# A change to a kernel

A Trainium2 kernel in raw Bass. Each change is traced through the code before it is run; then its result is given, and at the end why.

## The inputs

From the reference program:

~~~python
D_MODEL = 1024
BATCH = 1
SEQ = 256
DEPTH = 2
CHUNK = 64
MEM_LEN = 256
Q_BLOCK = 128
RMS_EPS = 1e-6
NEG_INF = -1e30
FOX_HEAD_DIM = 64
FOX_HEADS = (D_MODEL // 2) // FOX_HEAD_DIM
DIFF_QK_DIM = 64
DIFF_V_DIM = 2 * DIFF_QK_DIM
DIFF_HEADS = (D_MODEL // 2) // DIFF_V_DIM
ATTN_IN_WIDTH = 3 * FOX_HEADS * FOX_HEAD_DIM + FOX_HEADS + DIFF_HEADS * (4 * DIFF_QK_DIM + DIFF_V_DIM)
MLSTM_HEADS = 4
MLSTM_V_DIM = D_MODEL // MLSTM_HEADS
MLSTM_QK_DIM = MLSTM_V_DIM // 2
MLSTM_CONV = 4
MLSTM_IN_WIDTH = 2 * MLSTM_HEADS * MLSTM_QK_DIM + 2 * MLSTM_HEADS * MLSTM_V_DIM + 2 * MLSTM_HEADS
XATTN_HEADS = 4
XATTN_HEAD_DIM = D_MODEL // XATTN_HEADS
D_FF = 256 * math.ceil(8 * D_MODEL / 3 / 256)
FFN_CONV = 3
N_EVEN = (DEPTH + 1) // 2
N_ODD = DEPTH // 2
GRID_W = 64
CTX_LEN = 256
ROPE_BASE = 10000.0
EPS = 1e-6
MLA_HEADS = 8
MLA_NOPE = 64
MLA_ROPE = 32
MLA_QK = MLA_NOPE + MLA_ROPE
MLA_V = 64
MLA_Q_RANK = 384
MLA_KV_RANK = 256
GQA_HEADS = 8
GQA_KV_HEADS = 2
def setup_inputs(seed=0):
    out = dict(first_inputs(seed))
    for name, value in second_inputs(seed + 1).items():
        if name != "x":
            out[name + "_2"] = value
    return out
def setup_inputs(seed=0):
    import zlib
    import numpy as np
    out = dict(_drawn_inputs(seed))
    spreads = {}
    factors = {'mix_norm': 2.738,
     'xattn_norm': 8.0,
     'mem_norm': 8.0,
     'ffn_norm': 3.289,
     'diff_lk1': 8.0,
     'diff_lq2': 8.0,
     'diff_subln': 5.982,
     'mlstm_b_i': 64.0,
     'mlstm_head_norm': 8.0,
     'ffn_conv_b': 3.367,
     'final_norm': 2.994,
     'ctx_2': 3.317,
     'b_mod_2': 4.074,
     'g_norm1_2': 8.0,
     'g_norm2_2': 6.572,
     'g_cq_2': 8.0,
     'g_ckv_2': 8.0,
     'g_qn_mla_2': 8.0,
     'g_kn_mla_2': 8.0,
     'g_qn_gqa_2': 8.0,
     'g_kn_gqa_2': 8.0,
     'conv_b_2': 8.0}
    for name, (base, spread) in spreads.items():
        noise = np.random.default_rng([zlib.crc32(name.encode()), seed]).standard_normal(out[name].shape)
        drawn = base * np.exp(spread * noise) if base else spread * noise
        out[name] = __import__('jax').numpy.asarray(drawn.astype(out[name].dtype))
    for name, factor in factors.items():
        out[name] = (out[name] * factor).astype(out[name].dtype)
    return out
~~~

## The kernel

This version passes the check below. Parts that the changes do not touch are left out, as marked.

~~~python
from contextlib import ExitStack
import numpy as np
import concourse.bass as bass
from concourse import mybir
F32 = mybir.dt.float32
ALU = mybir.AluOpType
ACT = mybir.ActivationFunctionType
AX_X = mybir.AxisListType.X
P = 128
D = 1024
DK = D // P
T = 256
# ... lines 13 to 33 left out
    st.append(("foxin", cut(down_tiles(w, DK, range(8)) + down_tiles(w, DK, range(8), col=1544)
                            + wide_tiles(w, DK, 1024) + wide_tiles(w, DK, 2568))))
    st.append(("memv0", [wide_tiles(kv1, DK, D)]))
# ... lines 37 to 143 left out
    def tick(self, sem, *label):
        self.value[sem] = self.value.get(sem, 0) + 1
        assert label not in self.found, label
        self.found[label] = (sem, self.value[sem], 0)
        if self.open is not None:
            self.open.append(label)
        return self.handles[sem], 1
# ... lines 151 to 155 left out
    def of(self, *label, turn=0, back=0):
        if self.known is None:
            return self.handles["tensor_done"], 1
        sem, value, per_turn = self.known[label]
        return self.handles[sem], value + (turn - back) * per_turn if per_turn else value
# ... lines 161 to 166 left out
        self.before = dict(self.c.value)
# ... lines 168 to 180 left out
def two_blocks(nc, x_in, mem_in, ctx_in, c_in, small_in, weights_in, mod_in, out, known):
# ... lines 182 to 186 left out
    with ExitStack() as ctx:
# ... lines 188 to 195 left out
        tick, of = C.tick, C.of
        TD, SD, VD, GD = "tensor_done", "scalar_done", "vector_done", "gpsimd_done"
# ... lines 198 to 200 left out
        XN = sb("XN", [P, DK, 2 * T])
        SQ = sb("SQ", [P, DK, 2 * T])
# ... lines 203 to 216 left out
        PS = ctx.enter_context(nc.psum_tensor("PS", [P, 8, 512], F32))
# ... lines 218 to 224 left out
        MEMN = [area(10240, DK, T), XN[:, :, T:2 * T]]
        KM = [area(0, DK, T), X[:, :, T:2 * T]]
        VM = [area(2048, DK, T), SQ[:, :, T:2 * T]]
# ... lines 228 to 232 left out
        H = area(0, FM, 512)
# ... lines 234 to 251 left out
        QG = area(10240, 4, 512)
        KG = area(12288, 512)
        VG = area(12800, 4, P)
        FR = area(13312, 4, 512)
        OM = area(15360, 4, 512)
        OQ = area(17408, 4, 512)
        OF = SQ[:, 0:4, :]
        CQ = area(15360, 3, 512)
        CKV = area(16896, 2, 512)
        AB = spare[0][:, 0:2, :].rearrange("p r (l e) -> p r l e", l=2)
        Y = area(0, 8, 512)
        GT = PR
# ... lines 264 to 278 left out
        def claim(pe, bank):
            for label in lent.pop(bank, []):
                pe.wait_ge(*of(*label))
        def lend(bank, *labels):
            lent[bank] = list(labels)
        class Stream:
            slab, tile = 0, 0
        def next_tiles(pe, n=1):
            g, t = Stream.slab, Stream.tile
            if g == 0 and t == 0:
                pe.wait_ge(sems["landed_first"], 16)
            elif g == 0 and t == DK:
                pe.wait_ge(sems["landed_second"], 16)
            elif t == 0 or (g == 0 and t == 2 * DK):
                pe.wait_ge(sems[f"landed{g % 2}"], 16 * (g // 2 + 1))
            assert t + n <= len(table[g][1])
            Stream.tile += n
            return slots[g % 2][:, t * P:(t + n) * P]
        def used(mm):
            if Stream.tile == len(table[Stream.slab][1]):
                mm.then_inc(*tick(TD, "slab", Stream.slab))
# ... lines 300 to 302 left out
        def finish(mm, *label):
            s = used(mm)
            if s:
                C.found[label] = C.found[s]
            else:
                mm.then_inc(*tick(TD, *label))
        def tensor_norm(pe, s, units, first=0, end=None):
            for u, un in list(enumerate(units))[first:end]:
                bank = 6 + u % 2
                claim(pe, bank)
                last = len(un["pieces"]) - 1
                pieces = [0, last] if last else [0]
                chunks_of = lambda j: un["pieces"][j][2][:1] if j == 0 and last > 1 else un["pieces"][j][2]
                n = sum(len(chunks_of(j)) for j in pieces)
                i = 0
                for j in pieces:
                    chunks = chunks_of(j)
                    pe.wait_ge(*(of(s, "folded", u) if j == 0 and last > 1 else of(s, "sq", u, j)))
                    for chunk in chunks:
                        mm = pe.matmul(PS[0:un["parts"], bank, 0:un["n"]], un["ones"], chunk,
                                       start=i == 0, stop=i == n - 1)
                        i += 1
                mm.then_inc(*tick(TD, s, "ms", u))
                lend(bank, (s, "w", u))
        def scalar_square(act, s, units, u, j):
# ... lines 328 to 330 left out
            act.activation(sq, src, ACT.Square).then_inc(*tick(SD, s, "sq", u, j))
        def scalar_root(act, s, units, u):
# ... lines 333 to 336 left out
            act.activation(RT[0:un["parts"], u % 2, 0:un["n"]], un["pieces"][0][2][0], ACT.Sqrt)\
                .then_inc(*tick(SD, s, "rt", u))
        def scalar_shifts(act, s, units, u):
            for j, (o, _, _, shift, _) in enumerate(units[u]["outs"]):
                if shift is not None:
                    act.wait_ge(*of(s, "scaled", u, j))
                    act.activation(o, o, ACT.Identity, bias=shift).then_inc(*tick(SD, s, "out", u, j))
        def scalar_norm(act, s, units, after=()):
# ... lines 345 to 373 left out
        def vector_norm(dve, s, units, outs=True):
# ... lines 375 to 403 left out
        def norm_x(s, src, dst, gain, ready, segs, shift=None, scale=1.0, span=None):
# ... lines 405 to 412 left out
            return [dict(pieces=pieces, parts=P, ones=ones, n=n, scale=1.0 / D, eps="plain", outs=outs,
                         ready=ready, ring=2)]
        def tensor_linear(pe, s, jobs, j0=0):
            for j, job in enumerate(jobs, j0):
                claim(pe, job["bank"])
                last = len(job["groups"]) - 1
                for i, (o, terms) in enumerate(job["groups"]):
                    for k, (lhs, rhs, label) in enumerate(terms):
# ... lines 421 to 435 left out
                        mm = pe.matmul(o, l, r, start=k == 0, stop=k == len(terms) - 1,
                                       skip_group_check=True)
# ... lines 438 to 461 left out
                    op(eng).then_inc(*tick(sem, s, "read", j, r))
# ... lines 463 to 514 left out
        LATE = {u: [] for u in range(12)}
# ... lines 516 to 643 left out
        def scalar_up_seven(act, s, segs):
            n, _, centre = conv_spec(s[0], segs)
            h = n // 2
            if s[0] == "a":
                act.wait_ge(sems["loaded_c"], 16 * (int(s[1]) + 1))
                act.activation(MODC, MODC, ACT.Silu).then_inc(*tick(SD, s, "silu_c"))
            def body(i, turn, m):
# ... lines 651 to 661 left out
                for half in (1, 0):
                    if half == 0 and not start:
                        act.wait_ge(*w_of(s, "c12", i, turn))
                    act.activation(hb[:, half, :], src[half], ACT.Identity, bias=conv_col(s, m - 1, half, 3),
                                   scale=conv_col(s, m - 1, half, centre))\
                        .then_inc(*w_tick(s, SD, f"bias{half}", i, turn))
                if turn is not None or i < FM:
# ... lines 669 to 671 left out
                    act.activation(P1C[:, 0:h], PS[:, i % 2, 0:h], ACT.Copy).then_inc(*w_tick(s, SD, "p1_copied", i, turn))
                act.wait_ge(*w_of(s, "conv", i, turn))
                act.activation(hb[:, 0, :], hb[:, 0, :], ACT.Gelu_apprx_tanh if s[0] == "a" else ACT.Silu)\
                    .then_inc(*w_tick(s, SD, "act", i, turn))
# ... lines 676 to 756 left out
        def gpsimd_up_seven(pool, s, n, early=None):
# ... lines 758 to 769 left out
            def body(i, turn, m):
# ... lines 771 to 778 left out
                dst = H[:, m - 1, 0:n] if turn is None else H[:, bass.ds(m - 1, 1), 0:n]
                pool.tensor_tensor(dst, hb[:, 0, :], hb[:, 1, :], ALU.mult).then_inc(*w_tick(s, GD, "h", i, turn))
# ... lines 781 to 816 left out
        def tensor_down_seven(pe, s, pairs, n):
# ... lines 818 to 821 left out
            for p in range(pairs):
# ... lines 823 to 855 left out
                product("p3", a12, lambda k: b[1][1][:, k, :]).then_inc(*tick(TD, "slab", Stream.slab))
# ... lines 857 to 947 left out
        def tensor_attention(pe, s, units, ready=(), midway=None):
            for label in ready:
                pe.wait_ge(*of(*label))
            def scores(u):
                un = units[u]
                bank = SBANK + u % 3
                claim(pe, bank)
                for label in un.get("ready", []):
                    pe.wait_ge(*of(*label))
                if un["kind"] == "mlstm":
                    claim(pe, 7)
                    for c0, c1, lhs, rhs, a, z in un["decay"]:
                        mm = pe.matmul(PS[:, 7, c0:c1], lhs, rhs, start=a, stop=z, skip_group_check=True)
                    lend(7, (s, "decay", u))
                for c0, c1, lhs, rhs, a, z in un["scores"]:
                    mm = pe.matmul(PS[:, bank, c0:c1], lhs, rhs, start=a, stop=z, skip_group_check=True)
                mm.then_inc(*tick(TD, s, "scores", u))
                lend(bank, (s, "scores_read", u))
            def turn(u):
                un = units[u]
                bank = TBANK + u % 2
                claim(pe, bank)
# ... lines 970 to 973 left out
                lend(bank, (s, "probs_t", u))
            def values(u):
                un = units[u]
                bank = OBANK + un["out"] % 2
                if un["out_first"]:
                    claim(pe, bank)
                pe.wait_ge(*of(s, "probs_t", u))
                for r0, r1, c0, c1, v, t0, a, z in un["values"]:
                    mm = pe.matmul(PS[r0:r1, bank, c0:c1], v, PTR[:, u % 2, t0:t0 + c1 - c0],
                                   start=a, stop=z, skip_group_check=True)
                mm.then_inc(*tick(TD, s, "values", u))
                if un["out_last"]:
                    lend(bank, (s, "out", un["out"]))
# ... lines 987 to 995 left out
        def scalar_attention(act, s, units, midway=None):
            def exps(u):
# ... lines 998 to 1000 left out
                if un["kind"] == "mlstm":
                    for i, (c0, c1, _) in enumerate(un["rows"]):
                        op = act.activation(pr[:, c0:c1], pr[:, c0:c1], ACT.Exp, bias=un["bias"][i])
                    op.then_inc(*tick(SD, s, "exp", u))
# ... lines 1005 to 1012 left out
                op.then_inc(*tick(SD, s, "exp", u))
                if src is not pr:
                    C.found[(s, "scores_read", u)] = C.found[(s, "exp", u)]
            def output(u):
                un = units[u]
                if un["out_last"]:
                    act.wait_ge(*of(s, "values", u))
                    act.activation(un["dst"], un["src"](PS[:, OBANK + un["out"] % 2, :]), ACT.Copy)\
                        .then_inc(*tick(SD, s, "out", un["out"]))
# ... lines 1022 to 1094 left out
                if u >= LAG:
                    copy_t(u - LAG)
        def gpsimd_attention(pool, s, units):
            for u, un in enumerate(units):
                pool.wait_ge(*of(s, "rec2" if un["kind"] == "minus_lambda" else "rec", u))
                for i, (c0, c1, _) in enumerate(un["rows"]):
                    pr = PR[:, u % RING, c0:c1]
# ... lines 1102 to 1108 stand in the diff
                un = units[u]
                for i in range(2):
                    claim(pe, 2 * (u % 2) + i)
                for i, c0, c1, lhs, rhs, a, z in un["scores"]:
                    mm = pe.matmul(PS[:, 2 * (u % 2) + i, c0:c1], lhs, rhs, start=a, stop=z, skip_group_check=True)
                mm.then_inc(*tick(TD, s, "scores", u))
                for i in range(2):
                    lend(2 * (u % 2) + i, (s, "exp" if un["rows"][0][2] is None else "min", u))
            def turn(u):
                un = units[u]
                for i in (1, 0):
                    claim(pe, 4 + i)
                    pe.wait_ge(*of(s, "probs", u, i))
                    for a, b in un["blocks"]:
                        mm = pe.transpose(PS[:, 4 + i, b:b + P], PR[:, 2 * (u % 2) + i, a:a + P], ident)
                    mm.then_inc(*tick(TD, s, "turned", u, i))
# ... lines 1125 to 1131 stand in the diff
                    pe.wait_ge(*of(s, "probs_t", u, i))
                for i, r0, r1, c0, c1, v, t0, a, z in un["values"]:
                    mm = pe.matmul(PS[r0:r1, bank, c0:c1], v, PT[u % 2][:, i, t0:t0 + c1 - c0], start=a, stop=z,
                                   skip_group_check=True)
                mm.then_inc(*tick(TD, s, "values", u))
                if un["out_last"]:
                    lend(bank, (s, "out", un["out"]))
            for u in range(len(units) + 4):
                if u < len(units):
                    scores(u)
                if u == 1 and early:
                    early(pe)
# ... lines 1144 to 1149 stand in the diff
        def scalar_pairs(act, s, units, early=()):
            def exps(u):
                un = units[u]
                act.wait_ge(*of(s, "min", u))
                if u >= 2:
                    act.wait_ge(*of(s, "turned", u - 2, 0))
                if u >= RING:
                    act.wait_ge(*of(s, "rec", u - RING))
                src = PS if un["rows"][0][2] is None else PR
                for i in range(2):
                    for j, (c0, c1, _) in enumerate(un["rows"]):
                        r = i * len(un["rows"]) + j
                        op = act.activation(PR[:, 2 * (u % 2) + i, c0:c1], src[:, 2 * (u % 2) + i, c0:c1], ACT.Exp,
                                            bias=pair_min[:, u % RING, r:r + 1], scale=-1.0,
                                            accum_out=pair_sum[:, u % RING, r:r + 1])
                op.then_inc(*tick(SD, s, "exp", u))
            def output(u):
# ... lines 1167 to 1173 stand in the diff
                if u >= 2:
                    act.wait_ge(*of(s, "values", u - 2))
                n = P * len(units[u]["blocks"])
                act.activation(PT[u % 2][:, 1, 0:n], PS[:, 5, 0:n], ACT.Copy).then_inc(*tick(SD, s, "probs_t", u, 1))
            for u in range(len(units) + 4):
                if 2 <= u < len(units) + 2:
                    copy_t(u - 2)
                if u < len(units):
                    exps(u)
                if u < len(early):
                    early[u](act)
                if u >= 4:
                    output(u - 4)
        def vector_pairs(dve, s, units):
# ... lines 1188 to 1206 left out
            def recip(u):
# ... lines 1208 to 1218 left out
                for i in ((0, 1) if s in ("fox", "batt0", "batt1") else (1,)):
# ... lines 1220 to 1237 left out
        def gpsimd_pairs(pool, s, units):
            if s in ("fox", "batt0", "batt1"):
# ... lines 1240 to 1246 left out
        def feature_jobs(rhs, ready, n_tiles, reads, k_tiles=DK, segs=(0,), bank0=0, width=P, j0=0):
# ... lines 1248 to 1250 left out
            for j in range(n_tiles // per):
                bank = (bank0 + j) % 4
                groups = [(PS[0:width, bank, i * n:(i + 1) * n], [(width, rhs(k), ready(k)) for k in range(k_tiles)])
# ... lines 1254 to 1256 left out
        def copy_op(dst, src):
            return lambda e: e.tensor_copy(dst, src)
        def act_op(dst, src, func=ACT.Copy, **kw):
            return lambda e: e.activation(dst, src, func, **kw)
        def copies(_, bank):
            return PS[:, bank, :].rearrange("p (i t) -> p i t", i=2)
        def tensor_tokens(pe, s, lhs, token_tiles, k_tiles, halves, bank0, cols_n=512, ready=None, between=None, ring=4):
            for h in range(halves):
                base_slab, base_tile = Stream.slab, Stream.tile
                for t in range(token_tiles):
                    bank = (bank0 + t) % ring
                    claim(pe, bank)
                    Stream.slab, Stream.tile = base_slab, base_tile
                    for k in range(k_tiles):
                        if ready and h == 0 and t == 0:
                            pe.wait_ge(*of(*ready(k)))
                        if cols_n == 512:
                            r = next_tiles(pe, 4)
                        else:
                            r = next_tiles(pe, 1)
                        mm = pe.matmul(PS[:, bank, 0:cols_n], lhs(k, t), r, start=k == 0, stop=k == k_tiles - 1)
                    j = h * token_tiles + t
                    if t == token_tiles - 1:
                        finish(mm, s, "tok", j)
                    else:
                        mm.then_inc(*tick(TD, s, "tok", j))
                    lend(bank, (s, "tokread", j))
                    if between and j == 0:
                        between(pe)
                bank0 += token_tiles
        def reads_tokens(act, s, dsts, bank0, cols_n=512, ring=4):
            for j, dst in enumerate(dsts):
                act.wait_ge(*of(s, "tok", j))
                src = PS[:, (bank0 + j) % ring, 0:cols_n]
                if len(dst.shape) == 3:
                    src = src.rearrange("p (b t) -> p b t", t=T)
                act.activation(dst, src, ACT.Copy).then_inc(*tick(SD, s, "tokread", j))
        prog = {"tensor": [], "scalar": [], "vector": [], "gpsimd": []}
        def add(**parts):
            for e, f in parts.items():
                prog[e].append(f)
        def add_norm(s, units, after=()):
            add(tensor=lambda pe: tensor_norm(pe, s, units), scalar=lambda a: scalar_norm(a, s, units, after),
                vector=lambda d: vector_norm(d, s, units), gpsimd=lambda p: gpsimd_norm(p, s, units))
        def add_linear(s, jobs, j0=0):
            add(tensor=lambda pe: tensor_linear(pe, s, jobs, j0),
                scalar=lambda a: reads_linear(a, SD, "scalar", s, jobs, j0),
                vector=lambda d: reads_linear(d, VD, "vector", s, jobs, j0))
        def memory_keys(q):
            groups = [(PS[:, 5, i * T:(i + 1) * T],
                       [(P, MEMN[1][:, k, :], ("memnorm", "out", 0, DK + k)) for k in range(DK)]) for i in range(2)]
            return dict(bank=5, groups=groups, reads=[
                ("vector", copy_op(KM[1][:, 2 * q:2 * q + 2, :], copies(None, 5)))])
        def tensor_memory_values(pe, h, between=None, bank0=2):
            tensor_tokens(pe, f"memv{h}", lambda k, t: MEMN[1][:, k, t * P:(t + 1) * P], 2, DK, 1, bank0,
                          between=between, ring=8)
        def scalar_memory_values(act, h, bank0=2):
            reads_tokens(act, f"memv{h}", [VM[1][:, 4 * t + 2 * h:4 * t + 2 * h + 2, :] for t in range(2)], bank0, ring=8)
        def add_norm_within(s, units, fill_s, job):
            job["between"] = lambda pe: tensor_norm(pe, s, units)
# ... lines 1317 to 1319 left out
            add(scalar=lambda a: reads_linear(a, SD, "scalar", fill_s, [job]),
                vector=lambda d: reads_linear(d, VD, "vector", fill_s, [job]))
        def add_norm_aside(s, units, job):
            job["then"] = lambda pe: tensor_norm(pe, s, units)
            add(scalar=lambda a: scalar_norm(a, s, units), vector=lambda d: vector_norm(d, s, units),
                gpsimd=lambda p: gpsimd_norm(p, s, units))
        def add_tokens(s, lhs, token_tiles, k_tiles, halves, bank0, dsts, cols_n=512, ready=None, ring=4):
            add(tensor=lambda pe: tensor_tokens(pe, s, lhs, token_tiles, k_tiles, halves, bank0, cols_n, ready, ring=ring),
                scalar=lambda a: reads_tokens(a, s, dsts, bank0, cols_n, ring))
        def add_attention(s, units, ready=(), midway=(None, None)):
            add(tensor=lambda pe: tensor_attention(pe, s, units, ready, midway[0]),
# ... lines 1331 to 1338 stand in the diff
            n = T * len(segs)
            early = block == "b"
            add(tensor=lambda pe: tensor_up_seven(pe, s, norm, segs), scalar=lambda a: scalar_up_seven(a, s, segs),
                vector=lambda d: vector_up_seven(d, s, norm, segs),
                gpsimd=lambda p: gpsimd_up_seven(p, s, n, (lambda e: gpsimd_down_sums(e, s, 0)) if early else None))
            if block == "a":
                add(vector=lambda d: [vector_mod_tile(d, s, r, g) for r in range(5, 11) for g in range(2)])
            if aside:
# ... lines 1347 to 1365 left out
        def add_out(s, rhs, ready, k_tiles, segs, gate=None, needs=None, then=None, mod=None):
# ... lines 1367 to 1381 left out
            jobs = feature_jobs(rhs, ready or (lambda k: None), DK, reads, k_tiles=k_tiles, segs=segs)
# ... lines 1383 to 1404 left out
        def add_out_halves(s, rhs, ready, k_tiles, last, gate, norms, x_at, part=seg, seven=None):
# ... lines 1406 to 1409 left out
            def tensor(pe):
                if seven:
                    tensor_down_seven(pe, *seven)
                if not seven:
                    w = next_tiles(pe, first * k_tiles)
                    for k0 in (0, k_tiles - 4):
                        for m in range(first):
                            if k0 == 0:
                                claim(pe, bank_of(m))
                            for k in range(k0, k_tiles if k0 else k_tiles - 4):
                                if m == 0:
                                    for label in ready(k):
                                        pe.wait_ge(*of(*label))
                                a = (m * k_tiles + k) * P
                                mm = pe.matmul(PS[:, bank_of(m), 0:whole_n], w[:, a:a + P], rhs(k, slice(0, whole_n)),
                                               start=k == 0, stop=k == k_tiles - 1, skip_group_check=True)
                            if k0 == 0:
                                continue
                            if m == first - 1:
                                finish(mm, s, "job", m)
                            else:
                                mm.then_inc(*tick(TD, s, "job", m))
                            lend(bank_of(m), (s, "read", m, 0), (s, "read", m, 1))
                w = next_tiles(pe, len(last) * k_tiles)
                for g in range(2):
                    for i, m in enumerate(last):
                        claim(pe, bank_of(m))
                        for k in range(k_tiles):
                            a = (i * k_tiles + k) * P
                            mm = pe.matmul(PS[:, bank_of(m), part[g]], w[:, a:a + P], rhs(k, part[g]), start=k == 0,
                                           stop=k == k_tiles - 1, skip_group_check=True)
                            if g == 1 and (i, k) == x_at:
                                tensor_norm(pe, *n_x)
                        if g == 1 and i == len(last) - 1:
                            finish(mm, s, "half", m, g)
                        else:
                            mm.then_inc(*tick(TD, s, "half", m, g))
                        lend(bank_of(m), (s, "read", m, g))
# ... lines 1448 to 1494 left out
        def half_norms(s, gain, before, shift=None):
            return [[f"{s}{g}", norm_x(f"{s}{g}", X, XN, gain, after_out_half(before, g), [0], shift=shift, span=(g * P, P))]
                    for g in range(2)]
        def tensor_first_halves(pe, s, ready):
            w = next_tiles(pe, 4 * DK)
            for g in range(2):
                for m in range(4):
# ... lines 1502 to 1504 left out
                    for k in range(DK):
                        if m == 0:
                            pe.wait_ge(*of(*ready(k, g)))
# ... lines 1508 to 1533 left out
        def fox_units():
            units = []
            for t in range(4):
# ... lines 1537 to 1548 left out
                units.append(dict(scores=sc, rows=tri_rows("mask_causal"), blocks=TRI_BLOCKS, values=vals, out=t,
                                  out_first=True, out_last=True, dst=O1[:, t, :]))
            for h in range(4):
# ... lines 1552 to 1557 left out
                units.append(dict(scores=sc, rows=tri_rows("mask_chunk"), blocks=TRI_BLOCKS, values=vals, out=4 + h,
                                  out_first=True, out_last=True, dst=O1[:, 4 + h, :], minus_lambda=True))
            return units
        def cross_units(l):
            units = []
            for h in range(4):
# ... lines 1564 to 1568 left out
                for c in range(2):
                    for kt in range(2):
                        v = VM[l][:, 4 * kt + h, c * P:(c + 1) * P]
# ... lines 1572 to 1598 left out
        def vector_start(dve):
# ... lines 1600 to 1615 left out
            dve.tensor_scalar(tiny[:, 8:9], tiny[:, 4:5], -LAMBDA_INIT, None, ALU.add)\
                .then_inc(*tick(VD, "lambda", "ready"))
        def tensor_start(pe):
# ... lines 1619 to 1622 left out
            lend(5, ("lambda", "exps"))
        def scalar_start(act):
            act.wait_ge(sems["loaded_rest"], 16)
            act.wait_ge(*of("lambda", "sums"))
            act.activation(tiny[:, 2:4], PS[:, 5, 0:2], ACT.Exp).then_inc(*tick(SD, "lambda", "exps"))
        add(scalar=first_columns, vector=first_columns, tensor=first_columns)
        x_ready = [[] for _ in range(4)]
        prev_ready = x_ready
        for l in range(2):
            mixnorm = norm_x(f"mixnorm{l}", X, XN, lambda m, g, l=l: col(f"mix_norm{l}", m), prev_ready, [0])
            if l == 0:
# ... lines 1634 to 1637 left out
                un = dict(pieces=pieces, parts=P, ones=ones, n=T, scale=1.0 / D, eps="plain", ring=2,
                          ready=[[]] * 4,
                          outs=[(MEMN[i][:, m, :], MEM[:, m, :], col(f"mem_norm{i}", m), None, slice(0, T))
# ... lines 1641 to 1670 left out
                add_tokens("memkv0", lambda k, t: MEMN[0][:, k, t * P:(t + 1) * P], 2, DK, 2, 0,
                           [VM[0][:, 4 * t + 2 * h:4 * t + 2 * h + 2, :] for h in range(2) for t in range(2)])
# ... lines 1673 to 1676 left out
            ready = at_out(s, DK)
            xn = lambda k: XN[:, k, 0:T]
            if l == 0:
                fw = sm("fox_w").rearrange("p (k h) -> p k h", k=DK)
                gates = dict(bank=4, groups=[(PS[0:8, 4, 0:T], [(fw[:, k, :], xn(k), ready(k)) for k in range(DK)])],
# ... lines 1682 to 1684 left out
                add_log_sigmoid("fox", add, C, tick, of, rows, 8, 3, ("foxgate", "read", 0, 0), eps_col)
                def vector_fox_sum(dve):
                    dve.tensor_tensor_scan(rows[0:8, 0, :], select_ones(rows), rows[0:8, 3, :], 0.0, ALU.mult,
                                           ALU.add).then_inc(*tick(VD, "fox", "F"))
                def select_ones(_):
                    a = cols["ones"][0]
                    return small[0:8, a:a + T]
                add(vector=vector_fox_sum)
                def fox_reads(j, bank):
                    src = copies(None, bank)
                    kind, t = (j // 2) % 2, 2 * (j % 2) + 4 * (j // 4)
                    if kind == 0:
                        return [("scalar", act_op(Q1[:, t:t + 2, :], src, scale=-0.125))]
                    return [("vector", copy_op(K1[:, t:t + 2, :], src))]
# ... lines 1699 to 1716 stand in the diff
                lw = sm("lstm_w").rearrange("p (k h) -> p k h", k=DK)
                def tensor_lstm_gates(pe, lw=lw):
                    claim(pe, 4)
                    for k in range(DK):
                        pe.wait_ge(*of("mixnorm1", "out", 0, k))
                        for i in range(2):
                            mm = pe.matmul(PS[32 * i:32 * i + 4, 4, 0:T], lw[:, k, 4 * i:4 * i + 4], xn(k), start=k == 0,
                                           stop=k == DK - 1, skip_group_check=True)
                    mm.then_inc(*tick(TD, "lstmgate"))
                    lend(4, ("lstmgate", "read", 0, 1))
# ... lines 1727 to 1750 left out
                def scalar_lstm_rows(act):
                    act.wait_ge(*of("lstm", "minus_m"))
                    act.activation(rows[0:4, 7, :], rows[0:4, 6, :], ACT.Exp).then_inc(*tick(SD, "lstm", "floor"))
                def tensor_lstm_rows(pe):
                    claim(pe, 5)
# ... lines 1756 to 1762 left out
                    lend(5, ("lstm", "columns_read"))
# ... lines 1764 to 1768 left out
                def lstm_reads(j, bank):
                    out_ = []
                    for i in range(2):
                        m = 2 * j + i
                        dst = SQ[:, m, 0:T]
                        out_.append(("scalar", act_op(dst, PS[:, bank, i * T:(i + 1) * T], ACT.Copy,
# ... lines 1775 to 1790 left out
                def tensor_qk(pe, jobs=jobs):
                    tensor_linear(pe, "lstmqk", jobs)
                    for j in range(4):
                        lend(j, ("lstmconv", 0, 2 * j + 1))
                    tensor_lstm_rows(pe)
                def scalar_silu(act):
                    for m in range(0, 8, 2):
                        act.wait_ge(*of("lstmconv", 0, m + 1))
                        dst = (Q1 if m < 4 else K1)[:, m % 4:m % 4 + 2, :]
                        act.activation(dst, SQ[:, m:m + 2, 0:T], ACT.Silu).then_inc(*tick(SD, "lstmsilu", m))
# ... lines 1801 to 1805 left out
                add(tensor=tensor_qk, scalar=lambda a, jobs=jobs: reads_linear(a, SD, "scalar", "lstmqk", jobs),
# ... lines 1807 to 1810 left out
                def gain_op(j, i):
                    def op(act):
                        act.wait_ge(*of("lstmog", "read", j, 0))
                        o = OG[:, 2 * j + i, :]
                        return act.activation(o, o, ACT.Copy, scale=col("head_norm", 2 * j + i))
# ... lines 1816 to 1819 left out
                add_attention("lstmatt", lstm_units(), [("lstm", "columns_read"), ("lstmsilu", 6), ("lstmq", 2),
                                                        ("lstmin", "tokread", 3)],
                              midway=(lambda pe: tensor_memory_values(pe, 1, bank0=3),
                                      lambda a: scalar_memory_values(a, 1, bank0=3)))
                un = [dict(pieces=[(O1[:, 2 * h:2 * h + 2, :], SQ[:, 2 * h:2 * h + 2, 0:T],
                                    [SQ[:, 2 * h, 0:T], SQ[:, 2 * h + 1, 0:T]])], parts=P, ones=ones, n=T,
                           scale=1.0 / 256, eps="plain", ring=4, spare=Q1[:, 4 + h, :],
                           ready=[[("lstmatt", "out", h)]],
# ... lines 1828 to 1838 left out
                keys["between"] = lambda pe, un=un: tensor_norm(pe, "headnorm", un, 2)
# ... lines 1840 to 1862 left out
            else:
# ... lines 1864 to 1866 left out
                add(tensor=tensor_xq, scalar=lambda a, q_jobs=q_jobs: reads_linear(a, SD, "scalar", "xq1", q_jobs))
# ... lines 1868 to 1889 left out
        for l in range(2):
# ... lines 1891 to 1941 left out
            if l == 0:
                def q_reads(j, bank):
                    dst = CQ[:, j, :] if j < 3 else QG[:, j - 3, :] if j < 7 else FR[:, j - 7, :]
# ... lines 1945 to 1947 left out
            else:
                jobs = []
                for j in range(6):
# ... lines 1951 to 1955 left out
                    dst = CQ[:, t0:t0 + n, 0:T] if t0 < 3 else QG[:, t0 - 3:t0 - 3 + n, 0:T] if t0 < 7 else \
# ... lines 1957 to 1968 left out
            def tensor_rot(pe, name, ap, rot, bank, ready, ro=ro):
                claim(pe, bank)
                pe.wait_ge(*of(*ready))
# ... lines 1972 to 2003 left out
            def scalar_squares_early(act, l=l, hn=hn, nq=nq, gqa_job=gqa_job):
                act.wait_ge(*of(f"kv{l}", "read", 3, 0))
                act.activation(SQ_KG, KG, ACT.Square).then_inc(*tick(SD, hn, "sq", "KG"))
                for i in range(2):
                    act.wait_ge(*of(f"q{l}", "read", gqa_job[2 * i + 1], 0))
                    act.activation(SQ_GQ[i][:, :, 0:nq], QG[:, 2 * i:2 * i + 2, 0:nq], ACT.Square)\
                        .then_inc(*tick(SD, hn, "sq", "QG", i))
# ... lines 2011 to 2034 left out
            def scalar_low(act, s=s, nq=nq, hn=hn, q_dst=q_dst, q_sq=q_sq):
                for m in range(4):
                    if m % 2:
                        act.wait_ge(*of(s, "k", m))
                        act.activation(KN[:, m, :], PS[:, m, :], ACT.Copy).then_inc(*tick(SD, s, "kread", m))
                reads_tokens(act, s, [VA[:, t, :] for t in range(4)], 0)
                for m in range(4):
                    act.wait_ge(*of(s, "kread", m))
                    act.activation(SQ_KN[m], KN[:, m, :], ACT.Square).then_inc(*tick(SD, hn, "sq", "KN", m))
                for h in range(6):
                    act.wait_ge(*of(s, "qread", h))
                    act.activation(q_sq[h], q_dst[h], ACT.Square).then_inc(*tick(SD, hn, "sq", "Q", h))
# ... lines 2047 to 2086 left out
            def scalar_stat(act, hn=hn):
                act.wait_ge(*of(hn, "w"))
                act.activation(RST, WST, ACT.Sqrt).then_inc(*tick(SD, hn, "rt"))
# ... lines 2090 to 2134 left out
            def vector_out(dve, name, t, hn=hn, ro=ro, tiles=tiles, bank_of=bank_of):
                g, dst, src, n, _, _, gain, _ = tiles[name, t]
# ... lines 2137 to 2147 left out
            def tensor_four(pe, u, s4=s4, fu=fu, four_ready=four_ready):
                    if u < len(fu):
# ... lines 2150 to 2153 left out
                        for lt in range(2):
                            mm = pe.matmul(PS[:, bank, lt * T:(lt + 1) * T],
                                           FR[:, g4, g * T + lt * P:g * T + (lt + 1) * P], dd, start=True, stop=True,
                                           skip_group_check=True)
# ... lines 2158 to 2169 left out
            def scalar_four(act, u, s4=s4, fu=fu):
                if u < len(fu):
# ... lines 2172 to 2174 left out
                    act.activation(AB[:, u % 2, :, :], PS[:, 4 + u % 2, :].rearrange("p (l e) -> p l e", l=2),
                                   ACT.Copy).then_inc(*tick(SD, s4, "ab", u))
                if 1 <= u <= len(fu):
                    g, g4 = fu[u - 1]
                    act.wait_ge(*of(s4, "b", u - 1))
                    act.activation(OF[:, g4, seg[g]], PS[:, 6 + (u - 1) % 2, 0:T], ACT.Copy)\
                        .then_inc(*tick(SD, s4, "out", u - 1))
            lead = 4 if l == 0 else 3
            def tensor_heads(pe, l=l, fu=fu, order=order, tiles=tiles, bank_of=bank_of, stat=tensor_stat, hn=hn,
# ... lines 2184 to 2189 left out
                for o in order:
                    if o[0] == "S":
                        spread(pe, *o[1:])
                    elif o[0] == "R":
                        _, dst, _, _, _, _, _, rope = tiles[o[1:]]
# ... lines 2195 to 2230 left out
            for fam in range(2):
                for t in range(4):
# ... lines 2233 to 2240 left out
                    for g in segs:
                        dst = (OM if fam == 0 else OQ)[:, t, seg[g]]
# ... lines 2243 to 2278 left out
            def gate_whole(pe, i, s=s, nq=nq, slot_of=merge_slot):
                slot, _, _ = slot_of(0)
                claim(pe, i)
                for k in range(DK):
                    a = (i * DK + (k % 2) * 4 + k // 2) * P
                    mm = pe.matmul(PS[:, i, 0:nq], slot[:, a:a + P], XN[:, k, 0:nq], start=k == 0, stop=k == DK - 1,
                                   skip_group_check=True)
# ... lines 2286 to 2348 left out
            def scalar_merge(act, s=s, l=l, nq=nq, hq=hq, n_units=len(units)):
                act.wait_ge(*of(f"batt{l}", "turned", n_units - 1, 0))
                def sigmoid(j, src):
                    if j >= 4:
                        act.wait_ge(*of(s, "sum" if steps[j // 2 - 2][1] else "gated", j - 4))
                    act.activation(GT[:, j % 4, 0:nq], src, ACT.Sigmoid).then_inc(*tick(SD, s, "sig", j))
# ... lines 2355 to 2357 left out
                for u in range(1, len(steps)):
                    if l == 0 and u == 2:
                        act.wait_ge(sems["loaded_c"], 16 * 3)
                        act.activation(LATEC, LATEC, ACT.Silu).then_inc(*tick(SD, "late_silu"))
# ... lines 2362 to 2364 left out
                    act.activation(P1C[:, 0:hq], PS[:, BA, 0:hq], ACT.Copy).then_inc(*tick(SD, s, "p1_copied", u))
# ... lines 2366 to 2369 left out
            def vector_merge(dve, s=s, l=l, nq=nq, hq=hq, fu=fu, n_units=len(units), slot_of=merge_slot,
# ... lines 2371 to 2381 left out
                for u, (t, b) in enumerate(steps):
                    if u:
# ... lines 2384 to 2400 left out
                        late = LATE[u] if l == 0 else []
# ... lines 2402 to 2415 left out
                    for i in range(2):
# ... lines 2417 to 2419 left out
                        dst = Y[:, 2 * t + i, 0:nq] if b == 0 else GT[:, j % 4, 0:nq]
# ... lines 2421 to 2488 left out
        def _(sp):
# ... lines 2490 to 2515 left out
            while g < len(table):
# ... lines 2517 to 2570 left out
                if 4 <= v <= 12:
                    for q in range(len(LATE[v - 1]) and LATE[v - 1][0] + 2, min(LATE[v - 1][-1] + 3, MOD_TILES)):
                        sp.wait_ge(*of("late", q - 2))
# ... lines 2574 to 2584 left out
def add_log_sigmoid(s, add, C, tick, of, rows, n, r, ready, eps_col):
    def vector_part(dve):
        dve.wait_ge(*of(*ready))
# ... lines 2588 to 2600 left out
    add(vector=vector_part, scalar=scalar_part)
# ... lines 2602 to 2753 left out
~~~

## The check

Each version is built for the chip and then run in the instruction-level simulator with its race detector on. The run must end, and the outputs must be finite and agree with the reference within bounds. A version can fail by a data race, a semaphore race, a deadlock, NaN or inf, wrong values, a read of memory that it has not written, or a refusal by the build. The simulator fills memory that was never written with NaN and refuses most reads of bytes that still belong to an earlier tile.

## Change 1, to the kernel above

~~~diff
--- before.py
+++ after.py
@@ -1102,7 +1102,9 @@
                     op = pool.tensor_scalar(pr, pr, st_rec[:, u % RING, i:i + 1], None, ALU.mult)
                 op.then_inc(*tick(GD, s, "probs", u))
         PT = [PTR, RT]
-        def tensor_pairs(pe, s, units, ready, early=None, late=None):
+        def out_bank(s, un):
+            return 6 if s == "fox" else 6 + un["out"] % 2
+        def tensor_pairs(pe, s, units, ready, early=None, late=None, fill=None):
             for label in ready:
                 pe.wait_ge(*of(*label))
             def scores(u):
@@ -1125,7 +1127,7 @@
                     lend(4 + i, (s, "probs_t", u, i))
             def values(u):
                 un = units[u]
-                bank = 6 + un["out"] % 2
+                bank = out_bank(s, un)
                 if un["out_first"]:
                     claim(pe, bank)
                 for i in range(2):
@@ -1144,6 +1146,8 @@
                 if u >= 4:
                     values(u - 4)
                 if 2 <= u < len(units) + 2:
+                    if fill:
+                        fill(pe, u - 2)
                     turn(u - 2)
                 if u == len(units) and late:
                     late(pe)
@@ -1167,7 +1171,7 @@
                 un = units[u]
                 if un["out_last"]:
                     act.wait_ge(*of(s, "values", u))
-                    act.activation(un["dst"], PS[:, 6 + un["out"] % 2, 0:T], ACT.Copy)\
+                    act.activation(un["dst"], PS[:, out_bank(s, un), 0:T], ACT.Copy)\
                         .then_inc(*tick(SD, s, "out", un["out"]))
             def copy_t(u):
                 act.wait_ge(*of(s, "turned", u, 1))
@@ -1331,8 +1335,8 @@
                 scalar=lambda a: scalar_attention(a, s, units, midway[1]),
                 vector=lambda d: vector_attention(d, s, units),
                 gpsimd=lambda p: gpsimd_attention(p, s, units))
-        def add_pairs(s, units, ready=(), early=(None, ()), late=None):
-            add(tensor=lambda pe: tensor_pairs(pe, s, units, ready, early[0], late),
+        def add_pairs(s, units, ready=(), early=(None, ()), late=None, fill=None):
+            add(tensor=lambda pe: tensor_pairs(pe, s, units, ready, early[0], late, fill),
                 scalar=lambda a: scalar_pairs(a, s, units, early[1]),
                 vector=lambda d: vector_pairs(d, s, units), gpsimd=lambda p: gpsimd_pairs(p, s, units))
         def add_ffn(s, block, segs, norm, gate=None, aside=None, halves=None):
@@ -1699,18 +1703,41 @@
                 add_linear("foxin", feature_jobs(xn, lambda k: None, 16, fox_reads))
                 add_tokens("foxin", lambda k, t: XN[:, k, t * P:(t + 1) * P], 2, DK, 2, 0,
                            [V1[:, t, h * 512:(h + 1) * 512] for h in range(2) for t in range(2)])
+                def tensor_memv_first(pe, k):
+                    if k == 0:
+                        claim(pe, 7)
+                    mm = pe.matmul(PS[:, 7, :], MEMN[1][:, k, 0:P], next_tiles(pe, 4), start=k == 0, stop=k == DK - 1,
+                                   skip_group_check=True)
+                    if k == DK - 1:
+                        mm.then_inc(*tick(TD, "memv0", "tok", 0))
+                        lend(7, ("memv0", "tokread", 0))
+                        Stream.tile = 0
+                def tensor_memv_second(pe, between):
+                    claim(pe, 3)
+                    for k in range(DK):
+                        mm = pe.matmul(PS[:, 3, :], MEMN[1][:, k, P:T], next_tiles(pe, 4), start=k == 0, stop=k == DK - 1)
+                        if k == DK // 2 - 1:
+                            between(pe)
+                    finish(mm, "memv0", "tok", 1)
+                    lend(3, ("memv0", "tokread", 1))
+                def scalar_memv(act):
+                    for t, bank in enumerate((7, 3)):
+                        act.wait_ge(*of("memv0", "tok", t))
+                        act.activation(VM[1][:, 4 * t:4 * t + 2, :], PS[:, bank, :].rearrange("p (b t) -> p b t", t=T), ACT.Copy)\
+                            .then_inc(*tick(SD, "memv0", "tokread", t))
                 add_pairs("fox", fox_units(), [("fox", "F"), ("lambda", "ready"), ("foxin", "read", 5, 0),
-                                               ("foxin", "read", 7, 0), ("foxin", "tokread", 3)])
+                                               ("foxin", "read", 7, 0), ("foxin", "tokread", 3)],
+                          fill=tensor_memv_first)
                 un = [dict(pieces=[(O1[:, 4 + h, :], SQ[:, h, 0:T], [SQ[:, h, 0:T]])], parts=P, ones=ones, n=T,
                            scale=SUBLN_SCALE / P, eps="subln", ring=4, spare=OG[:, h, :], ready=[[("fox", "out", 4 + h)]],
                            outs=[(O1[:, 4 + h, :], O1[:, 4 + h, :], col("subln"), None, slice(0, T))])
                       for h in range(4)]
                 def tensor_subln(pe, un=un):
                     tensor_norm(pe, "subln", un, 0, 3)
-                    tensor_memory_values(pe, 0, between=lambda pe: tensor_norm(pe, "subln", un, 3))
+                    tensor_memv_second(pe, lambda pe: tensor_norm(pe, "subln", un, 3))
                 add(tensor=tensor_subln, scalar=lambda a, un=un: scalar_norm(a, "subln", un),
                     vector=lambda d, un=un: vector_norm(d, "subln", un))
-                add(scalar=lambda a: scalar_memory_values(a, 0))
+                add(scalar=scalar_memv)
                 add_out("mixout0", lambda k: O1[:, k, :],
                         lambda k: ("fox", "out", 3) if k < 4 else ("subln", "out", k - 4, 0), DK, [0])
             else:
~~~

### Trace

1. The diff, hunk by hunk.
 - `out_bank` gives bank 6 for every "fox" output and `6 + un["out"] % 2` for other names. `tensor_pairs` gains `fill`.
 - `values` takes its bank from `out_bank`.
 - `fill(pe, u - 2)` runs before `turn(u - 2)` for 2 <= u < len(units)+2.
 - `output` in `scalar_pairs` reads PSUM at `out_bank`.
 - `add_pairs` passes `fill` along.
 - The layer-0 hunk adds `tensor_memv_first` (bank 7, one k per fox unit), `tensor_memv_second` (bank 3) and `scalar_memv` (reads banks 7 and 3, writes VM[1]). They replace `tensor_memory_values(pe, 0, ...)` and `scalar_memory_values(a, 0)`, which used banks 2 and 3. Labels are ("memv0","tok",t) and ("memv0","tokread",t).

2. Does the output bank agree between writer and reader? `values` writes `PS[r0:r1, bank, ...]` with bank 6, and `output` reads `PS[:, out_bank(s, un), 0:T]`, also 6. Every fox unit has out_first and out_last True. Unit 0 lends bank 6 on ("fox","out",0), and unit 1 claims it and waits for that copy. Scalar does `exps(u)` and then `output(u-4)`. PE's `values(1)`, at u=5, waits for output 0, which scalar issues at its own u=4. That step needs only exps(4), whose scores PE issued at u=4. No cycle arises there, only less overlap.

3. Does `fill` run exactly eight times? `fox_units` appends one unit per t in range(4) and one per h in range(4), so there are 8 units, and u-2 runs over 0..7. DK = 1024/128 = 8. At k=0 bank 7 is claimed and start is True. A middle trip, k=4, has start and stop both False. At k=7 stop is True, tok 0 is ticked, and bank 7 is lent on ("memv0","tokread",0). The group is opened and closed once.

4. Is another group opened in bank 7 while this one spans the loop? Scores use banks 0..3 through `2 * (u % 2) + i`, turns use 4 and 5, and values use 6. None touches bank 7, so no start flag clears its written bits. The Trainium skill's PSUM page limits such a clear to the bank and quadrants being written. The accumulation survives.

5. Weight stream. `st.append(("memv0", [wide_tiles(kv1, DK, D)]))` is one slab. Each k takes `next_tiles(pe, 4)`, so the tile count goes 0, 4, ..., 32. At k=0, t == 0 and the landed semaphore is awaited. After k=7 `Stream.tile = 0` returns to the slab's start without calling `used`. The second pass again reads tiles 0..31 and `finish` sees the slab's end. This assumes 32 tiles (8 times 512/128), the same count the removed `tensor_tokens` consumed with `cols_n=512`. The slab is released once, after both passes.

6. MEMN[1] is `XN[:, :, T:2 * T]`. Its first read moves from subln to fox unit 0's turn. The removed call passed no `ready`, and neither does the new one. PE has by now waited for ("fox","F"), which vector issues after its memnorm work, and for the mixnorm outputs through the foxin chain. Which engine writes each of `memnorm`'s outputs is in left-out lines, so no fault can be shown here.

7. Operands. The output is 512 fp32 columns, one bank, with stationary `MEMN[1][:, k, 0:P]` 128 by 128. The scalar copy reads PSUM as (2, 256) and writes `VM[1][:, 4*t:4*t+2, :]`. With h=0 the old slice was `4 * t + 2 * h`, so the destination is the same. All are legal.

8. What happens to bank 7 after fox? PE's next program part is `tensor_subln`, which starts with `tensor_norm(pe, "subln", un, 0, 3)`. For u=0 the bank is 6: the claim waits for the last fox output, ("fox","out",7), which scalar issues inside `scalar_pairs`. That closes.
 For u=1 the line is `bank = 6 + u % 2`, which is 7, and then `claim(pe, bank)`. The entry `lent[7]` holds ("memv0","tokread",0) since k=7, and nothing claimed bank 7 in between (step 4). So PE waits here for that label.

9. Who raises ("memv0","tokread",0), and when? Only `scalar_memv`, by `.then_inc(*tick(SD, s...))` in its printed form `tick(SD, "memv0", "tokread", t)`. Its place in the scalar program is `add(scalar=scalar_memv)`, after `add(tensor=tensor_subln, scalar=lambda a, un=un: scalar_norm(a, "subln", un), ...)`. `add` appends each function to its engine's list, so scalar must finish all of `scalar_norm` for subln first. The awaited SD value also lies above all of that norm's SD ticks.

10. Can `scalar_norm` finish without PE's unit 1? Its root is `act.activation(RT[...], un["pieces"][0][2][0], ACT.Sqrt)`, ticking "rt". That source is the unit's square chunk, which serves as the matmul's moving operand and must then hold the mean square. `lend(bank, (s, "w", u))` shows that "w" is the step that reads the bank. The statistic for unit 1 exists only after the `mm.then_inc(*tick(TD, s, "ms", u))` of unit 1. The waits on lines 333 to 336 and the body of `scalar_norm` are left out, but a root of unit 1 without its statistic would give no norm at all.
 The chain is: PE before ms(1) waits for tokread 0; scalar issues tokread 0 after the root of unit 1; that root waits for w(1); w(1) waits for ms(1). It closes on itself.

11. Did the earlier order have this cycle? The removed call used banks 2 and 3 and came after subln units 0 to 2. Bank 7 was lent by a fox output, which scalar issues in `scalar_pairs`, before the norm. Then subln unit 3, in `between`, claimed bank 7 on ("subln","w",1). No memv0 read stood before any subln statistic. The cycle comes from placing the first half in bank 7 ahead of the norm while its reader stayed behind the norm.

12. The remaining place: `tensor_memv_second` claims bank 3, lent by the last odd fox unit on ("fox","exp") or ("fox","min"), both long done. Its `between` at k=3 puts subln unit 3 in bank 7. That is sound on its own, but it is never reached.

13. Weighing. Data placement, flags, tile counts and operands hold. The wait of step 8 against the scalar order of step 9 is certain on every schedule, since both queues are in program order. It is met before any output is written. PE is expected to stop at subln unit 1 and scalar at that unit's root, with vector waiting for ms(1). The forecast is a deadlock.

Verdict before the run: it deadlocks (chance of passing: 4 in 100).

### Result

The version deadlocked.

~~~text
DeadlockException: Deadlock detected!
simulate(): machine quiescent with 10 timeline(s) still parked — deadlock:
  Core 0: PE waits for ACT, ACT waits for DVE, DVE waits for PE.
  The program has branches, so an instruction said to be still to come may never run.
  Core 0: PE is stuck at I-607 (EventSemaphore, just before kernel.py:322): scalar_done (Sem101) is 53 and must be >= 58. ACT I-8386 (Activation, kernel.py:337) would add 1, but ACT is stuck at it; 651 more instructions would add to it.
  Core 0: ACT is stuck at I-8386 (Activation, kernel.py:337): vector_done (Sem102) is 119 and must be >= 120. DVE I-11026 (TensorScalarPtr, kernel.py:391) would add 1, but DVE is stuck at it; 1550 more instructions would add to it.
  Core 0: DVE is stuck at I-11026 (TensorScalarPtr, kernel.py:391): tensor_done (Sem100) is 63 and must be >= 64. PE I-608 (Matmult, kernel.py:322) would add 1, but comes 1 instruction after I-607, where PE is stuck; 909 more instructions would add to it.
  Core 0: PL is stuck at I-15759 (TensorTensor, kernel.py:361): scalar_done (Sem101) is 53 and must be >= 61. ACT I-8386 (Activation, kernel.py:337) would add 1, but ACT is stuck at i
~~~

## Trying a fix

Steps 8 to 10 found it: PE needs scalar_done 58, the bank 7 copy; ACT at 53 needs vector_done 120; DVE needs tensor_done 64, from I-608 behind PE. Issuing that copy before subln's `scalar_norm` keeps bank 7 and breaks the cycle.

~~~diff
--- before.py
+++ after.py
@@ -1721,12 +1721,12 @@
                     finish(mm, "memv0", "tok", 1)
                     lend(3, ("memv0", "tokread", 1))
-                def scalar_memv(act):
-                    for t, bank in enumerate((7, 3)):
-                        act.wait_ge(*of("memv0", "tok", t))
-                        act.activation(VM[1][:, 4 * t:4 * t + 2, :], PS[:, bank, :].rearrange("p (b t) -> p b t", t=T), ACT.Copy)\
-                            .then_inc(*tick(SD, "memv0", "tokread", t))
+                def scalar_memv(act, t, bank):
+                    act.wait_ge(*of("memv0", "tok", t))
+                    act.activation(VM[1][:, 4 * t:4 * t + 2, :], PS[:, bank, :].rearrange("p (b t) -> p b t", t=T), ACT.Copy)\
+                        .then_inc(*tick(SD, "memv0", "tokread", t))
                 add_pairs("fox", fox_units(), [("fox", "F"), ("lambda", "ready"), ("foxin", "read", 5, 0),
                                                ("foxin", "read", 7, 0), ("foxin", "tokread", 3)],
                           fill=tensor_memv_first)
+                add(scalar=lambda a: scalar_memv(a, 0, 7))
                 un = [dict(pieces=[(O1[:, 4 + h, :], SQ[:, h, 0:T], [SQ[:, h, 0:T]])], parts=P, ones=ones, n=T,
                            scale=SUBLN_SCALE / P, eps="subln", ring=4, spare=OG[:, h, :], ready=[[("fox", "out", 4 + h)]],
@@ -1738,5 +1738,5 @@
                 add(tensor=tensor_subln, scalar=lambda a, un=un: scalar_norm(a, "subln", un),
                     vector=lambda d, un=un: vector_norm(d, "subln", un))
-                add(scalar=scalar_memv)
+                add(scalar=lambda a: scalar_memv(a, 1, 3))
                 add_out("mixout0", lambda k: O1[:, k, :],
                         lambda k: ("fox", "out", 3) if k < 4 else ("subln", "out", k - 4, 0), DK, [0])
~~~

PE finishes bank 7's group in the fox loop, so scalar can issue tokread 0 right after `scalar_pairs`, needing nothing from subln; PE's claim then passes. VM[1] takes SQ columns T to 2 * T, apart from subln's 0 to T. The remaining risks are an unprinted user of those columns, the early read of MEMN[1], and a fault behind bank 3's group interrupted by `between`. Both copies still occur once, so success is likely. Chance of passing: 84 in 100.

The patched version passed the check.

The pass confirms that the cycle is gone and shows no second fault. The patch cures: bank 7, the early first half and both copies remain, and only the first copy's place in scalar's order moves, so subln's norm on scalar now starts behind it. The forecast's risks, the early read of MEMN[1] among them, drew no error in the simulator; the patched version was not run on a chip.

## Why change 1 failed

The deciding rule comes from the code: an engine executes its parts in `add` order, so a wait must not need an increment queued behind work that needs the waiter. Before the change the memory values used banks 2 and 3, and subln unit 1 claimed a bank lent by a fox output, copied before the norm.

A chip would hang too: the same semaphore waits form the cycle, and the Trainium skill's page on debugging hangs lists unsatisfiable waits as a cause (not run).

The trace in hindsight. Steps 8 to 10 decided it. Step 2 is false in "That step needs only exps(4)": scalar's trip 4 also runs `copy_t(2)`, and `output(0)` waits for values 0. PE issues both turn 2 and values 0 in its trip 4, before values 1, so the absence of a cycle there stands. Step 9's quote "`.then_inc(*tick(SD, s...))`" is not the code, which has `tick(SD, "memv0", "tokread", t)`, as that step then says.

Step 10 inferred the root's wait and the body of `scalar_norm` from left-out lines; the message bears out the chain. Step 6 left the writers of memnorm's outputs open, and step 5 assumed 32 tiles; the patched version, which keeps the early read and the tile counts, shows no fault in the simulator.

To carry over. When a matmul result is moved to another PSUM bank or earlier on PE, find the next claim of that bank and check that the engine releasing it has its read queued before any work that depends on that claim, and that the read itself waits for nothing that does.
